# A change to a kernel

A Trainium2 kernel in raw Bass. Each change is traced through the code before it is run; then its result is given, and at the end why.

## The inputs

From the reference program:

~~~python
D_MODEL = 1024
BATCH = 1
SEQ = 1024
DEPTH = 1
DEC_BATCH = 8
DEC_SEQ = 8
PAST_LEN = 8192
PAGE_SIZE = 128
CONV_DIM = D_MODEL // 2
CONV_W = 3
GLA_HEADS = 4
GLA_DK = D_MODEL // 2
GLA_DV = D_MODEL
GLA_HEAD_K = GLA_DK // GLA_HEADS
GLA_HEAD_V = GLA_DV // GLA_HEADS
GLA_GATE_RANK = 16
GLA_GATE_TAU = 16.0
GLA_CHUNK = 16
PEER_HEADS = 8
PEER_NKEYS = 128
PEER_EXPERTS = PEER_NKEYS * PEER_NKEYS
PEER_QDIM = 256
PEER_HALF = PEER_QDIM // 2
PEER_TOPK = 16
PEER_BLOCK = 128
N_MOD = 6
EPS = 1e-6
IN_SIZES = (CONV_DIM, CONV_DIM, CONV_DIM, GLA_DK, GLA_DK, GLA_DV, GLA_DV, D_MODEL, D_MODEL, GLA_GATE_RANK)
W_IN_COLS = sum(IN_SIZES)
kernel_name = "hybrid_conv_gla_peer_decoder_step"
_drawn_inputs = setup_inputs
def setup_inputs(seed: int = 0) -> dict:
    key = jax.random.key(seed)
    ks = jax.random.split(key, 26)
    def nrm(k, shape, scale):
        return jax.random.normal(k, shape, jnp.float32) * scale
    def gain(k, width):
        return 1.0 + nrm(k, (DEPTH, width), 0.05)
    return {
        'x_prompt': nrm(ks[0], (BATCH, SEQ, D_MODEL), 1.0),
        'x_sample': nrm(ks[1], (DEC_BATCH, DEC_SEQ, D_MODEL), 1.0),
        'c_prompt': nrm(ks[2], (BATCH, D_MODEL), 1.0),
        'c_sample': nrm(ks[3], (DEC_BATCH, D_MODEL), 1.0),
        'state_conv': nrm(ks[4], (DEPTH, DEC_BATCH, CONV_W - 1, CONV_DIM), 1.0),
        'state_gla': nrm(ks[5], (DEPTH, DEC_BATCH, GLA_HEADS, GLA_HEAD_K, GLA_HEAD_V), 1.0),
        'norm_mix_pre': gain(ks[6], D_MODEL),
        'norm_mix_post': gain(ks[7], D_MODEL),
        'norm_ffn_pre': gain(ks[8], D_MODEL),
        'norm_ffn_post': gain(ks[9], D_MODEL),
        'w_ada': nrm(ks[10], (DEPTH, D_MODEL, N_MOD * D_MODEL), 0.5 * D_MODEL ** -0.5),
        'b_ada': nrm(ks[11], (DEPTH, N_MOD * D_MODEL), 0.02),
        'w_in': nrm(ks[12], (DEPTH, D_MODEL, W_IN_COLS), D_MODEL ** -0.5),
        'conv_w': nrm(ks[13], (DEPTH, CONV_W, CONV_DIM), CONV_W ** -0.5),
        'conv_b': nrm(ks[14], (DEPTH, CONV_DIM), 0.02),
        'w_alpha': nrm(ks[15], (DEPTH, GLA_GATE_RANK, GLA_DK), GLA_GATE_RANK ** -0.5),
        'b_alpha': nrm(ks[16], (DEPTH, GLA_DK), 0.1),
        'gla_norm_w': gain(ks[17], GLA_DV),
        'w_proj_a': nrm(ks[18], (DEPTH, CONV_DIM, D_MODEL), CONV_DIM ** -0.5),
        'w_proj_b': nrm(ks[19], (DEPTH, GLA_DV, D_MODEL), GLA_DV ** -0.5),
        'w_out': nrm(ks[20], (DEPTH, D_MODEL, D_MODEL), D_MODEL ** -0.5),
        'peer_wq': nrm(ks[21], (DEPTH, D_MODEL, PEER_HEADS * PEER_QDIM), D_MODEL ** -0.5),
        'peer_subkeys': nrm(ks[22], (DEPTH, PEER_HEADS, 2, PEER_NKEYS, PEER_HALF), PEER_HALF ** -0.5),
        'peer_u': nrm(ks[23], (DEPTH, PEER_EXPERTS, D_MODEL), D_MODEL ** -0.5),
        'peer_v': nrm(ks[24], (DEPTH, PEER_EXPERTS, D_MODEL), PEER_HEADS ** -0.5),
    }
def setup_inputs(seed=0):
    import zlib
    import numpy as np
    out = dict(_drawn_inputs(seed))
    spreads = {}
    factors = {'norm_ffn_post': 3.907, 'conv_b': 2.772}
    for name, (base, spread) in spreads.items():
        noise = np.random.default_rng([zlib.crc32(name.encode()), seed]).standard_normal(out[name].shape)
        drawn = base * np.exp(spread * noise) if base else spread * noise
        out[name] = __import__('jax').numpy.asarray(drawn.astype(out[name].dtype))
    for name, factor in factors.items():
        out[name] = (out[name] * factor).astype(out[name].dtype)
    return out
~~~

## The kernel

This version passes the check below. Parts that the changes do not touch are left out, as marked.

~~~python
import numpy as np
import concourse.bass as bass
from concourse import mybir
from concourse.alu_op_type import AluOpType as ALU
from contextlib import ExitStack
F32 = mybir.dt.float32
F32R = mybir.dt.float32r
BF16 = mybir.dt.bfloat16
U32 = mybir.dt.uint32
ACT = mybir.ActivationFunctionType
AX = mybir.AxisListType
P = 128
D = 1024
KD = D // P
SEQ = 1024
NSEQ, LSEQ = 8, 8
T = SEQ + NSEQ * LSEQ
NC = 1 + NSEQ
NT = -(-T // P)
TAIL = T - (NT - 1) * P
# ... lines 21 to 23 left out
CW = 3
# ... lines 25 to 28 left out
PH, NK, TOPK = 8, 128, 16
HK = PH * TOPK
GR = 32
# ... lines 32 to 34 left out
    def __init__(self, eng, sem, base=0):
        self.eng, self.sem, self.base, self.n = eng, sem, base, 0
    def __call__(self, ins, passed=None):
# ... lines 38 to 42 left out
def rows(t):
    return P if t < NT - 1 else TAIL
# ... lines 45 to 64 left out
class Scope:
# ... lines 66 to 75 left out
    def sb(self, name, shape, dt=F32):
        return self.tensors.enter_context(self.nc.sbuf_tensor(f"{self.name}_{name}", shape, dt))
    def ps(self, name, shape):
        return self.tensors.enter_context(self.nc.psum_tensor(f"{self.name}_{name}", shape, F32))
    def sem(self, name):
        self.sems.append(self.nc.alloc_semaphore(f"{self.name}_{name}"))
        return self.sems[-1]
# ... lines 83 to 92 left out
def split(nc, pool, hi, lo, raw, high, low, count):
    nc.gpsimd.tensor_copy(hi, raw).then_inc(high, 1)
    pool.wait_ge(high, count)
    nc.gpsimd.tensor_tensor(lo, raw, hi.bitcast(F32), ALU.subtract).then_inc(low, 1)
def norm_squares(nc, act, s, src, sq, ready=None, chunks=range(KD)):
# ... lines 98 to 116 left out
def norm_sems(sc, tag=""):
# ... lines 118 to 136 left out
        step(nc.vector.scalar_tensor_tensor(out=x[:, k, 0:SEQ], in0=tmp[:, 0:SEQ], scalar=gain[:, k, 0:1],
                                            in1=x[:, k, 0:SEQ], op0=ALU.mult, op1=ALU.add))
        nc.vector.tensor_tensor(x[:, k, SEQ:T], x[:, k, SEQ:T], tmp[:, SEQ:T], ALU.add).then_inc(done, 1)
def condition_phase(nc, A, G):
    with Scope(nc, "cond") as sc:
# ... lines 142 to 157 left out
        sig, silu, w_used, r_out, t_mm, mod_out, own, ready, done, high, low = (sc.sem(n) for n in (
            "sig silu w_used r_out t_mm mod_out own ready done high low").split())
        ns = norm_sems(sc)
        PS = G["PS"]
# ... lines 162 to 249 left out
                step(nc.vector.tensor_tensor(G["gate"][:, n], seg(gate), g(2 * n + 1), ALU.mult))
# ... lines 251 to 253 left out
def heads_phase(nc, A, G):
    with Scope(nc, "gla") as sc:
# ... lines 256 to 258 left out
        h_hi, h_lo, PS = G["h_hi"], G["h_lo"], G["PS"]
# ... lines 260 to 279 left out
        S = sc.sb("S", [P, DV])
# ... lines 281 to 295 left out
        M = {n: sc.sem(n) for n in names}
# ... lines 297 to 299 left out
        tiles = [(t, rows(t), 0 if t < NT - 1 else 1) for t in range(NT)]
# ... lines 301 to 356 left out
                    pool.sem_inc(M["passed"], 1)
# ... lines 358 to 360 left out
            pe.sem_inc(M["r_mm"], 6)
            pe.sem_inc(M["v_mm"], NT)
# ... lines 363 to 439 left out
                    nc.tensor.transpose(PS[:, 5, 0:DK], K[:, LV, :], G["ident"][:, :]).then_inc(M["t_mm"], 1)
# ... lines 441 to 546 left out
        def _(dve):
# ... lines 548 to 555 left out
            with dve.Fori(0, H) as i:
                step = Steps(dve, M["own"], OWN * i + 1)
# ... lines 558 to 632 left out
                for e in range(2):
                    step(nc.vector.tensor_tensor(r[:, e, :], r[:, e, :], sg[:, e, :], ALU.mult))
                    nc.vector.scalar_tensor_tensor(out=o[:, e, :], in0=o[:, e, :], scalar=gnorm[:, bass.ds(2 * i + e, 1)],
                                                   in1=r[:, e, :], op0=ALU.mult, op1=ALU.mult).then_inc(M["normed"], 1)
                dve.wait_ge(M["normed"], 2 * i + 2)
                assert step.n == OWN
class Weights:
    def __init__(self, sc, blocks, used, sources):
# ... lines 641 to 643 left out
        self.high, self.low, self.passed = sc.sem("w_high"), sc.sem("w_low"), sc.sem("w_passed")
        self.landed = [sc.sem(f"w_in{b}") for b in range(blocks)]
    def bring(self, sp, steps, between=None):
        def step(i, later=True):
            for b, src in enumerate(self.sources):
                if later:
                    sp.wait_ge(self.low, self.n * (i - 1) + b + 1)
                nk = src(0).shape[1]
                sp.dma_start(self.raw[:, b, 0:nk], src(i)).then_inc(self.landed[b], 16)
        step(0, later=False)
# ... lines 654 to 657 left out
    def first_highs(self, nc, act):
        for b, src in enumerate(self.sources):
            nk = src(0).shape[1]
            act.wait_ge(self.landed[b], 16)
            nc.scalar.activation(self.hi[:, b, 0:nk], self.raw[:, b, 0:nk], ACT.Copy).then_inc(self.high, 1)
    def first_lows(self, nc, dve):
        for b, src in enumerate(self.sources):
            nk = src(0).shape[1]
            dve.wait_ge(self.high, b + 1)
            nc.vector.tensor_tensor(self.lo[:, b, 0:nk], self.raw[:, b, 0:nk], self.hi[:, b, 0:nk].bitcast(F32),
                                    ALU.subtract).then_inc(self.low, 1)
    def split(self, nc, pool, steps):
        pool.wait_ge(self.low, self.n)
        with pool.Fori(1, steps) as i:
            for b, src in enumerate(self.sources):
                nk = src(0).shape[1]
                pool.wait_ge(self.landed[b], 16 * i + 16)
                sem, first, more = self.used(b)
                pool.wait_ge(sem, more * (i - 1) + first)
                pool.sem_inc(self.passed, 1)
                split(nc, pool, self.hi[:, b, 0:nk], self.lo[:, b, 0:nk], self.raw[:, b, 0:nk], self.high, self.low,
                      self.n * i + b + 1)
# ... lines 680 to 682 left out
def split_inputs(nc, sc, tag, hi, lo, raw, source, chunks):
    slots = raw.shape[1]
    landed = [sc.sem(f"{tag}_in{b}") for b in range(slots)]
    high, low = sc.sem(f"{tag}_high"), sc.sem(f"{tag}_low")
# ... lines 687 to 691 left out
    def highs(act):
        for k in range(chunks):
            act.wait_ge(landed[k % slots], 16 * (k // slots) + 16)
            nc.scalar.activation(hi[:, k, :], raw[:, k % slots, :], ACT.Copy).then_inc(high, 1)
    def lows(dve):
        for k in range(chunks):
            dve.wait_ge(high, k + 1)
            nc.vector.tensor_tensor(lo[:, k, :], raw[:, k % slots, :], hi[:, k, :].bitcast(F32), ALU.subtract).then_inc(low, 1)
    return fetch, highs, lows, low
def conv_phase(nc, A, G):
    with Scope(nc, "conv") as sc:
        NB = 6
        PS = G["PS"]
# ... lines 705 to 711 left out
        small_in, c_mm, h_mm, b_mm, c_out, u_out, b_out, conv_out, own, saved = (sc.sem(n) for n in (
# ... lines 713 to 716 left out
        OPS = 3 + 2 * CW
# ... lines 718 to 732 left out
        def _(pe):
            with pe.Fori(0, CC // 2) as i:
                for n in range(NB):
# ... lines 736 to 742 left out
                    for last in w.project(nc, pe, 2 * i + c, kind, sets(n), G["h_hi"], G["h_lo"]):
                        last.then_inc((c_mm, h_mm, b_mm)[kind], 1)
        @block.scalar
        def _(act):
            act.sem_inc(b_out, 3)
            w.first_highs(nc, act)
            with act.Fori(0, CC // 2) as i:
                for n in (0, 2, 3, 5):
# ... lines 751 to 756 left out
                    for b, (t0, m) in enumerate(TB):
                        act.wait_ge(mm, 6 * i + 3 * c + b + 1)
                        nc.scalar.activation(dst[:, t0:t0 + m], sets(n)[b][:, 0:m], ACT.Copy).then_inc(out, 1)
        @block.vector
        def _(dve):
# ... lines 762 to 767 left out
            with dve.Fori(0, CC // 2) as i:
                step = Steps(dve, own, 2 * OPS * i + 1)
                for c in range(2):
                    ch = bass.ds(2 * i + c, 1)
                    step(nc.vector.tensor_copy(us[:, :, 0:CW - 1], past[:, ch].rearrange("p a s w -> p (a s) w")))
                    for b, (t0, m) in enumerate(TB):
                        dve.wait_ge(h_mm, 6 * i + 3 * c + b + 1)
# ... lines 775 to 795 left out
                    nc.vector.tensor_tensor(a_in[:, ch].rearrange("p a t -> p (a t)"), y[:, :], bg[:, :],
                                            ALU.mult).then_inc(conv_out, 1)
                    dve.wait_ge(conv_out, 2 * i + c + 2)
                    assert step.n == OPS * (c + 1)
def gate_phase(nc, A, G):
    with Scope(nc, "side") as sc:
        PS = G["PS"]
        sig = sc.sb("sig", [P, 2, 2, T])
        mm, out, free = (sc.sem(n) for n in "mm out free".split())
        saved = [sc.sem(f"saved{b}") for b in range(2)]
# ... lines 806 to 843 left out
def merge_phase(nc, A, G):
    with Scope(nc, "merge") as sc:
        PS, merged = G["PS"], G["merged"]
# ... lines 847 to 851 left out
        mm, part, done = (sc.sem(n) for n in "mm part done".split())
        sig_in = sc.sem("sig_in")
# ... lines 854 to 881 left out
        def _(dve):
# ... lines 883 to 885 left out
            with dve.Fori(0, KD) as i:
                dve.wait_ge(sig_in, 16 * i + 16)
                for n in range(2):
                    for b, (t0, m) in enumerate(TB):
                        dve.wait_ge(mm, 6 * i + 3 * n + b + 1)
                        nc.vector.tensor_tensor(parts[:, n, t0:t0 + m], sets(n)[b][:, 0:m], sig[:, n, t0:t0 + m],
                                                ALU.mult).then_inc(part, 1)
                dve.wait_ge(part, 6 * i + 12)
                nc.vector.tensor_tensor(merged[:, bass.ds(i, 1)].rearrange("p a t -> p (a t)"), parts[:, 0, :], parts[:, 1, :],
                                        ALU.add).then_inc(done, 1)
# ... lines 896 to 898 left out
        self.first, self.second, self.n = first, second, n
# ... lines 900 to 902 left out
def out_phase(nc, A, G):
    with Scope(nc, "out") as sc:
        NB = 2
        PS, merged = G["PS"], G["merged"]
# ... lines 907 to 911 left out
        x_in, mm, m_out, own, saved, high, low = (sc.sem(n) for n in "x_in mm m_out own saved high low".split())
        x2_done, h2_done = sc.sem("x2_done"), sc.sem("h2_done")
# ... lines 914 to 948 left out
        def _(act):
            act.sem_inc(m_out, 6)
            for k in range(KD):
                if k == KD // 2:
                    w.first_highs(nc, act)
                nc.scalar.activation(m_hi[:, k, :], merged[:, k, :], ACT.Copy).then_inc(high, 1)
            with act.Fori(0, KD // NB) as i:
                for n in range(NB):
                    for b, (t0, q) in enumerate(TB):
                        act.wait_ge(mm, 6 * i + 3 * n + b + 1)
                        nc.scalar.activation(m[:, bass.ds(2 * i + n, 1), t0:t0 + q].rearrange("p a t -> p (a t)"),
                                             sets(n)[b][:, 0:q], ACT.Copy).then_inc(m_out, 1)
# ... lines 961 to 967 left out
            for k in range(KD):
                act.wait_ge(h2_done, k + 1)
                nc.scalar.activation(m_hi[:, k, :], m[:, k, :], ACT.Copy).then_inc(high, 1)
        @block.vector
        def _(dve):
            step = Steps(dve, own)
            for k in range(KD):
# ... lines 975 to 977 left out
                nc.vector.tensor_tensor(m_lo[:, k, :], merged[:, k, :], m_hi[:, k, :].bitcast(F32),
                                        ALU.subtract).then_inc(low, 1)
# ... lines 980 to 984 left out
def stream_weights(sp, steps, w, w_in, used, sources):
    for b, src in enumerate(sources):
        sp.dma_start(w[:, b, 0:src(0).shape[1]], src(0)).then_inc(w_in[b], 16)
    with sp.Fori(1, steps) as i:
        for b, src in enumerate(sources):
            mm, first, more = used(b)
            sp.wait_ge(mm, more * (i - 1) + first)
            sp.dma_start(w[:, b, 0:src(0).shape[1]], src(i)).then_inc(w_in[b], 16)
def keys_phase(nc, A, G):
    with Scope(nc, "keys") as sc:
        NB = 2
        PS = G["PS"]
# ... lines 997 to 1004 left out
        w_in = [sc.sem(f"w_in{b}") for b in range(NB)]
        sub_in, q_mm, q_out, s_mm, s_out, own, listed, passed, high, low, q_free, passed_pool = (sc.sem(n) for n in (
            "sub_in q_mm q_out s_mm s_out own listed passed high low q_free passed_pool").split())
        kept = sc.sem("kept")
# ... lines 1009 to 1013 left out
        OPS = 5
        @block.sync
        def _(sp):
            stream_weights(sp, PH, w, w_in, lambda b: (low, b + 1, NB), [lambda i, b=b: A["w_query"][2 * i + b] for b in range(NB)])
            sp.wait_ge(listed, 2 * PH + 2)
# ... lines 1019 to 1022 left out
        def _(pe):
            pe.wait_ge(sub_in, 16)
            with pe.Fori(0, PH) as i:
                for n in range(NB):
                    pe.wait_ge(low, NB * i + n + 1)
# ... lines 1028 to 1039 left out
        def _(pool):
            pool.wait_ge(low, NB)
            with pool.Fori(1, PH) as i:
                for n in range(NB):
                    pool.wait_ge(w_in[n], 16 * i + 16)
                    pool.wait_ge(q_free, NB * i + n + 1)
# ... lines 1046 to 1048 left out
        def _(act):
# ... lines 1050 to 1052 left out
            for n in range(NB):
                act.wait_ge(w_in[n], 16)
                nc.scalar.activation(w_hi[:, n], w[:, n], ACT.Copy).then_inc(high, 1)
            with act.Fori(0, PH) as i:
                for n in range(NB):
                    for b, (t0, m) in enumerate(TB):
                        act.wait_ge(q_mm, 6 * i + 3 * n + b + 1)
                        nc.scalar.activation(qT[:, n, t0:t0 + m], sets(n)[b][:, 0:m], ACT.Copy).then_inc(q_out, 1)
                    act.sem_inc(q_free, 1)
                for n in range(NB):
                    act.wait_ge(s_mm, 2 * i + n + 1)
                    act.wait_ge(listed, 2 * i + n + 1)
                    nc.scalar.activation(s1[:, n, 0:NT - 1, :], pairbank(n), ACT.Copy).then_inc(s_out, 1)
                    nc.scalar.activation(s1[0:TAIL, n, NT - 1, :], lone(n), ACT.Copy).then_inc(s_out, 1)
        @block.vector
        def _(dve):
            dve.sem_inc(listed, 2)
            for n in range(NB):
                dve.wait_ge(high, n + 1)
                nc.vector.tensor_tensor(w_lo[:, n], w[:, n], w_hi[:, n].bitcast(F32), ALU.subtract).then_inc(low, 1)
# ... lines 1073 to 1075 left out
            with dve.Fori(0, PH) as i:
                for n in range(NB):
                    step = Steps(dve, own, OPS * (NB * i + n) + 2)
                    dve.wait_ge(s_out, 4 * i + 2 * n + 6)
                    dve.sem_inc(passed, 1)
# ... lines 1081 to 1095 left out
                    for dst, src in ((G["best"], best), (G["place"], place)):
                        last = nc.vector.tensor_copy(dst[:, 0:NT - 1, side, :].rearrange("p t a k -> p t (a k)"), src[:, 0:NT - 1, :])
                        last = nc.vector.tensor_copy(dst[0:TAIL, NT - 1, side, :].rearrange("p a k -> p (a k)"), src[0:TAIL, NT - 1, :])
                    step(last)
                    dve.sem_inc(listed, 1)
def token_order(t):
    groups = rows(t) // GR
    return [(c, j) for c in range(GR) for j in range(groups)]
# ... lines 1104 to 1341 stand in the diff
                sv = best[:, t].rearrange("p (h s) k -> p h s k", s=2)
                si = place[:, t].rearrange("p (h s) k -> p h s k", s=2)
                if part == 0:
                    step(nc.vector.tensor_tensor(sums[:].rearrange("p h (a b) -> p h a b", a=TOPK),
                                                 sv[:, :, 0, :, None].broadcast_to([P, PH, TOPK, TOPK]),
                                                 sv[:, :, 1, None, :].broadcast_to([P, PH, TOPK, TOPK]), ALU.add), M["passed"])
                    for hh in range(PH):
                        last = nc.vector.max(top[:, hh, 0:8], sums[:, hh, :])
                    step(last, M["passed"])
                    for hh in range(PH):
                        nc.vector.max_index(at[:, hh, 0:8], top[:, hh, 0:8], sums[:, hh, :])
                        last = nc.vector.match_replace(sums2[:, hh, :], top[:, hh, 0:8], sums[:, hh, :], LOWEST)
                    step(last, M["passed"])
                if part == 1:
                    for hh in range(PH):
                        last = nc.vector.max(top[:, hh, 8:16], sums2[:, hh, :])
                    step(last, M["passed"])
                    for hh in range(PH):
                        last = nc.vector.max_index(at[:, hh, 8:16], top[:, hh, 8:16], sums2[:, hh, :])
                    step(last)
                    nc.vector.tensor_tensor(diff[:], top[:], top[:, :, 0:1].broadcast_to([P, PH, TOPK]),
                                            ALU.subtract).then_inc(M["d_out"], 1)
                    atf = at[:].rearrange("p h k -> p (h k)")
                    step(nc.vector.tensor_scalar(half[0][:, :], atf, 4, None, ALU.logical_shift_right))
                    step(nc.vector.tensor_scalar(half[1][:, :], atf, TOPK - 1, None, ALU.bitwise_and))
                    for n in range(2):
                        step(nc.vector.tensor_copy(halff[n][:, :], half[n][:, :]))
                if part in (2, 3):
                    n = part - 2
                    step(nc.vector.tensor_tensor(eq, halff[n][:, :, None].broadcast_to([P, HK, TOPK]),
# ... lines 1372 to 1434 stand in the diff
        x, acc = sc.sb("x", [P, KD, T]), sc.sb("acc", [P, KD, T])
        sq = sc.sb("sq", [P, 2, T])
        root, tmp = sc.sb("root", [P, T]), sc.sb("tmp", [P, T])
        x_in, acc_in, own, done, saved = (sc.sem(n) for n in "x_in acc_in own done saved".split())
        ns = norm_sems(sc)
# ... lines 1440 to 1442 left out
        def _(sp):
            sp.dma_start(acc[:], A["peer"]).then_inc(acc_in, 16)
# ... lines 1445 to 1466 left out
        G = {"PS": top.ps("PS", [P, 8, 512])}
# ... lines 1468 to 1490 left out
def blocks_of(w):
    k, n = w.shape
    return np.ascontiguousarray(w.reshape(k // P, P, n // P, P).transpose(2, 1, 0, 3))
def arrange(i):
    i = {k: np.asarray(v) for k, v in i.items()}
    sizes = (D // 2, D // 2, D // 2, H * DK, H * DK, H * DV, H * DV, D, D, RANK)
    cuts = np.cumsum((0,) + sizes)
    part = [i["w_in"][0][:, a:b] for a, b in zip(cuts[:-1], cuts[1:])]
    bg, cg, hin, q, k, v, r, ga, gb = (blocks_of(p) for p in part[:9])
# ... lines 1500 to 1506 stand in the diff
        "ada_bias": chunked(i["b_ada"][0]),
        "gains": chunked(np.concatenate([i["norm_mix_pre"], i["norm_mix_post"], i["norm_ffn_pre"], i["norm_ffn_post"]])),
        "w_ada": i["w_ada"][0].reshape(KD, P, 12, 512).transpose(2, 1, 0, 3),
        "w_low": part[9].reshape(KD, P, RANK).transpose(1, 0, 2),
        "w_alpha": np.concatenate([i["w_alpha"][0], i["b_alpha"]]),
        "gla_norm": chunked(i["gla_norm_w"][0]),
        "seq_rows": seq_rows, "mask_sums": sums, "mask_pairs": pairs,
        "w_heads": np.stack([q, k, v[0::2], v[1::2], r[0::2], r[1::2]], 1),
        "state": i["state_gla"][0].transpose(1, 2, 0, 3),
        "conv_w": chunked(i["conv_w"][0]), "conv_b": chunked(i["conv_b"][0]),
        "conv_state": chunked(i["state_conv"][0]).transpose(0, 3, 1, 2),
        "w_conv": np.stack([cg, hin, bg], 1),
        "w_gate_ab": np.stack([ga, gb], 1),
# ... lines 1520 to 1527 stand in the diff
         "out_gla_p": (H, DK, DV), "out_gla_s": (H, DK, NSEQ, DV)}
_SCRATCH = {"ob": (H, P, 2, T), "a_in": (P, CC, T), "sig": (KD, P, 2, T), "x2": (P, KD, T), "h2": (P, KD, T), "peer": (P, KD, T), "best": (P, NT, 2 * PH, TOPK), "place": (P, NT, 2 * PH, TOPK)}
def kernel(**inputs):
    import concourse.bacc as bacc
    from concourse.bass_utils import run_bass_kernel_spmd
    nc = bacc.Bacc("TRN2", target_bir_lowering=False, num_devices=1)
    arrays, A = {}, {}
    for name, a in arrange(inputs).items():
        arrays[f"in_{name}"] = a
        A[name] = nc.dram_tensor(f"in_{name}", a.shape, F32, kind="ExternalInput").ap()
    for name, shape in _OUTS.items():
        A[name] = nc.dram_tensor(name, shape, F32, kind="ExternalOutput").ap()
    for name, shape in _SCRATCH.items():
        A[name] = nc.dram_tensor(f"scratch_{name}", shape, F32, kind="Internal").ap()
# ... lines 1542 to 1549 left out
~~~

## The check

Each version is built for the chip and then run in the instruction-level simulator with its race detector on. The run must end, and the outputs must be finite and agree with the reference within bounds. A version can fail by a data race, a semaphore race, a deadlock, NaN or inf, wrong values, a read of memory that it has not written, or a refusal by the build. The simulator fills memory that was never written with NaN and refuses most reads of bytes that still belong to an earlier tile.

## Change 1, to the kernel above

~~~diff
--- before.py
+++ after.py
@@ -1104,238 +1104,209 @@
 def gather_phase(nc, A, G):
     with Scope(nc, "peer") as sc:
         PS = G["PS"]
-        NUV, NZ, ND, BT = 11, 3, 4, 4
-        uv = sc.sb("uv", [P, NUV, 2 * D])
+        NU, NV, NZ, BT = 8, 12, 3, 4
+        u, v = sc.sb("u", [P, NU, D]), sc.sb("v", [P, NV, D])
         best, place = sc.sb("best", [P, NT, 2 * PH, TOPK]), sc.sb("place", [P, NT, 2 * PH, TOPK])
         zw = sc.sb("zw", [P, NZ * BT, 2 * GR - 1])
-        dots, ge = sc.sb("dots", [P, ND, BT]), sc.sb("ge", [P, ND, BT])
+        dots, ge, w = sc.sb("dots", [P, 2, HK]), sc.sb("ge", [P, HK]), sc.sb("w", [P, HK])
+        wT = sc.sb("wT", [P, 2, P])
         sums, sums2 = sc.sb("sums", [P, PH, TOPK * TOPK]), sc.sb("sums2", [P, PH, TOPK * TOPK])
         top, at = sc.sb("top", [P, PH, TOPK]), sc.sb("at", [P, PH, TOPK], U32)
         half = [sc.sb(f"half{n}", [P, HK], U32) for n in range(2)]
         halff = [sc.sb(f"halff{n}", [P, HK]) for n in range(2)]
         eq = sums2[:].rearrange("p h (k a) -> p (h k) a", a=TOPK)
-        route = sc.sb("route", [P, 3, HK])
-        routeT = sc.sb("routeT", [P, 2, 3, P])
-        idx = sc.sb("idx", [P, 2, P], U32)
+        pair = sc.sb("pair", [P, 2, HK])
+        gate = sc.sb("gate", [P, 2, HK])
+        expert = sc.sb("expert", [P, HK])
+        idx, idxT = sc.sb("idx", [P, 2, HK], U32), sc.sb("idxT", [P, 2, P], U32)
         diff, total = sc.sb("diff", [P, PH, TOPK]), sc.sb("total", [P, PH])
         h = sc.sb("h", [P, KD, P])
-        first, second = sc.sb("first", [P, KD, P], BF16), sc.sb("second", [P, KD, P])
-        third = sc.sb("third", [P, KD, P], BF16)
-        hp = sc.sb("hp", [P, KD, P // GR, 3, GR], BF16)
-        hT = sc.sb("hT", [3 * GR, 2, P // GR, D], BF16)
-        sel, sel_in = sc.sb("sel", [3 * GR, GR, P], BF16), sc.sb("sel_in", [3 * GR, GR])
-        ident = sc.sb("ident", [P, P], BF16)
+        hT = sc.sb("hT", [P, 2, D])
         y, yT = sc.sb("y", [P, D]), sc.sb("yT", [P, KD, P])
-        names = ("lists_in sel_landed ready zeros own passed d_out e_out r_mm r_out idx_set h_in h_one h_two h_three h_four "
-                 "x_mm x_out spread dotted gelled weighed v_mm y_out y_mm yT_out y_saved").split()
+        names = ("lists_in zeros own passed d_out e_out n_mm n_set idx_set h_in h_mm h_out "
+                 "dotted gelled weighed w_mm w_out spread v_mm y_out y_mm yT_out y_saved").split()
         M = {n: sc.sem(n) for n in names}
-        uv_in = [sc.sem(f"uv_in{b}") for b in range(NUV)]
+        u_in = [sc.sem(f"u_in{b}") for b in range(NU)]
+        v_in = [sc.sem(f"v_in{b}") for b in range(NV)]
         block = sc.block()
-        OPS = 18
+        OPS = 19
         tiles = range(NT)
         order = [token_order(t) for t in tiles]
         before = [sum(len(order[q]) for q in range(t)) for t in tiles]
         per = [len(order[t]) // BT for t in tiles]
         batches = [sum(per[:t]) for t in tiles]
         row = lambda c, j: j * GR + c
+        NB = P // BT
         @block.sync
         def _(sp):
             sp.dma_start(best[:], A["best"]).then_inc(M["lists_in"], 16)
             sp.dma_start(place[:], A["place"]).then_inc(M["lists_in"], 16)
-            sp.dma_start(sel_in[:], A["sel"]).then_inc(M["sel_landed"], 16)
             for t in tiles:
                 if t:
-                    sp.wait_ge(M["h_four"], t)
+                    sp.wait_ge(M["h_mm"], 2 * t)
                 sp.dma_start(h[:, :, 0:rows(t)], A["h2"][:, :, t * P:t * P + rows(t)]).then_inc(M["h_in"], 16)
-                if t:
-                    sp.wait_ge(M["yT_out"], 2 * t)
-                    sp.dma_start(A["peer"][:, :, (t - 1) * P:t * P], yT[:]).then_inc(M["y_saved"], 16)
-            sp.wait_ge(M["yT_out"], 2 * NT)
-            sp.dma_start(A["peer"][:, :, (NT - 1) * P:T], yT[:, :, 0:TAIL]).then_inc(M["y_saved"], 16)
+                if t >= 2:
+                    sp.wait_ge(M["yT_out"], 2 * (t - 1))
+                    sp.dma_start(A["peer"][:, :, (t - 2) * P:(t - 1) * P], yT[:]).then_inc(M["y_saved"], 16)
+            for t in (NT - 2, NT - 1):
+                sp.wait_ge(M["yT_out"], 2 * t + 2)
+                sp.dma_start(A["peer"][:, :, t * P:t * P + rows(t)], yT[:, :, 0:rows(t)]).then_inc(M["y_saved"], 16)
             sp.wait_ge(M["y_saved"], 16 * NT)
         @block.gpsimd
         def _(pool):
             nc.gpsimd.memset(zw[:], 0.0).then_inc(M["zeros"], 1)
-            def remainder(t):
-                m = rows(t)
-                pool.wait_ge(M["h_one"], t + 1)
-                nc.gpsimd.tensor_tensor(second[:, :, 0:m], h[:, :, 0:m], first[:, :, 0:m], ALU.subtract).then_inc(M["h_two"], 1)
-            def last_piece(t):
-                m = rows(t)
-                pool.wait_ge(M["h_three"], t + 1)
-                pool.wait_ge(M["h_two"], t + 1)
-                nc.gpsimd.tensor_tensor(hp[:, :, 0:m // GR, 2, :], second[:, :, 0:m].rearrange("p k (j c) -> p k j c", c=GR),
-                                        third[:, :, 0:m].rearrange("p k (j c) -> p k j c", c=GR),
-                                        ALU.subtract).then_inc(M["h_four"], 1)
-            remainder(0)
-            last_piece(0)
-            for t in tiles:
-                pool.wait_ge(M["idx_set"], t + 1)
-                for i, (c, j) in enumerate(order[t]):
-                    n = before[t] + i
-                    if n >= NUV:
-                        pool.wait_ge(M["v_mm"], (n - NUV) // BT + 1)
-                    nc.gpsimd.indirect_dma_start(out=uv[:, n % NUV, :], out_offset=None, in_=A["uv"],
-                                                 in_offset=bass.IndirectOffsetOnAxis(ap=idx[:, t % 2, row(c, j):row(c, j) + 1], axis=0)
-                                                 ).then_inc(uv_in[n % NUV], 16)
-                    if i == 44 and t + 1 < NT:
-                        remainder(t + 1)
-                    if i == 64 and t + 1 < NT:
-                        last_piece(t + 1)
+            def fetch_u(t, s):
+                n = HK * t + s
+                if n >= NU:
+                    pool.wait_ge(M["dotted"], n - NU + 1)
+                nc.gpsimd.indirect_dma_start(out=u[0:rows(t), n % NU, :], out_offset=None, in_=A["u"],
+                                             in_offset=bass.IndirectOffsetOnAxis(ap=idx[0:rows(t), t % 2, s:s + 1], axis=0)
+                                             ).then_inc(u_in[n % NU], 16)
+            def fetch_v(t, i):
+                c, j = order[t][i]
+                n = before[t] + i
+                if n >= NV:
+                    pool.wait_ge(M["v_mm"], (n - NV) // BT + 1)
+                nc.gpsimd.indirect_dma_start(out=v[:, n % NV, :], out_offset=None, in_=A["v"],
+                                             in_offset=bass.IndirectOffsetOnAxis(ap=idxT[:, t % 2, row(c, j):row(c, j) + 1], axis=0)
+                                             ).then_inc(v_in[n % NV], 16)
+            for t in range(NT + 1):
+                if t < NT:
+                    pool.wait_ge(M["idx_set"], t + 1)
+                    pool.wait_ge(M["n_set"], t + 1)
+                for n in range(P):
+                    if t < NT:
+                        fetch_u(t, n)
+                    if t and n < len(order[t - 1]):
+                        fetch_v(t - 1, n)
         @block.tensor
         def _(pe):
-            def turn(t):
+            def turn(t, e):
                 m = rows(t)
-                pe.wait_ge(M["h_four"], t + 1)
-                pe.wait_ge(M["h_three"], t + 1)
-                for j in range(m // GR):
-                    for e in range(2):
-                        n = 2 * (4 * t + j) + e
-                        pe.wait_ge(M["x_out"], n)
-                        for k in range(KD // 2):
-                            last = nc.tensor.matmul(PS[0:3 * GR, 6, k * P:(k + 1) * P],
-                                                    hp[:, e * KD // 2 + k, j].rearrange("p n c -> p (n c)"), ident[:, :],
-                                                    start=True, stop=True)
-                        last.then_inc(M["x_mm"], 1)
-            def routes(t):
+                pe.wait_ge(M["h_in"], 16 * t + 16)
+                pe.wait_ge(M["h_out"], 2 * (t - 1) + e + 1 if t else 0)
+                for k in range(KD // 2):
+                    last = nc.tensor.transpose(PS[0:m, e, k * P:(k + 1) * P], h[:, e * KD // 2 + k, 0:m], G["ident"][:, :])
+                last.then_inc(M["h_mm"], 1)
+            def names_turned(t):
+                m = rows(t)
                 pe.wait_ge(M["own"], OPS * t + OPS)
-                pe.wait_ge(M["r_out"], t)
-                pe.wait_ge(M["yT_out"], max(2 * (t - 1), 0))
-                for n in range(3):
-                    last = nc.tensor.transpose(PS[:, 7, n * P:(n + 1) * P], route[:, n, :], G["ident"][:, :])
-                last.then_inc(M["r_mm"], 1)
-            def spread(t, i):
-                c, j = order[t][i]
-                n = before[t] + i
-                if n >= 2:
-                    pe.wait_ge(M["dotted"], n - 1)
-                for e in range(2):
-                    last = nc.tensor.matmul(PS[:, 2 * (n % 2) + e, :], sel[:, c, :], hT[:, t % 2, j, e * 512:(e + 1) * 512],
-                                            start=True, stop=True)
-                last.then_inc(M["spread"], 1)
+                pe.wait_ge(M["n_set"], t)
+                nc.tensor.transpose(PS[:, 6, 0:m], expert[0:m, :], G["ident"][0:m, 0:m]).then_inc(M["n_mm"], 1)
+            def weights_turned(t):
+                m = rows(t)
+                pe.wait_ge(M["weighed"], t + 1)
+                pe.wait_ge(M["w_out"], t)
+                nc.tensor.transpose(PS[:, 6, P:P + m], w[0:m, :], G["ident"][0:m, 0:m]).then_inc(M["w_mm"], 1)
             def gathered(t, q):
-                pe.wait_ge(M["weighed"], batches[t] + q + 1)
+                pe.wait_ge(M["spread"], batches[t] + q + 1)
                 if q == 0:
                     pe.wait_ge(M["y_out"], t)
                 for e in range(2):
                     for i in range(BT * q, BT * q + BT):
                         c, j = order[t][i]
                         n = before[t] + i
+                        if e == 0:
+                            pe.wait_ge(v_in[n % NV], 16 * (n // NV) + 16)
                         z = n % (NZ * BT)
                         last = nc.tensor.matmul(PS[j * GR:(j + 1) * GR, 4 + e, :], zw[:, z, GR - 1 - c:2 * GR - 1 - c],
-                                                uv[:, n % NUV, D + e * 512:D + (e + 1) * 512],
+                                                v[:, n % NV, e * 512:(e + 1) * 512],
                                                 start=(c == 0), stop=(c == GR - 1), skip_group_check=True)
                 last.then_inc(M["v_mm"], 1)
-            def back(t):
+            def back(t, e):
                 m = rows(t)
                 pe.wait_ge(M["y_out"], t + 1)
-                pe.wait_ge(M["r_out"], min(t + 2, NT))
-                for e in range(2):
-                    pe.wait_ge(M["yT_out"], 2 * t + e)
-                    for k in range(KD // 2):
-                        last = nc.tensor.transpose(PS[:, 7, k * P:k * P + m], y[0:m, (e * 4 + k) * P:(e * 4 + k + 1) * P],
-                                                   G["ident"][0:m, 0:m])
-                    last.then_inc(M["y_mm"], 1)
-            pe.wait_ge(M["ready"], 2)
-            routes(0)
-            turn(0)
-            pe.wait_ge(M["x_out"], 2 * 4)
-            for t in tiles:
-                for q in range(per[t]):
-                    spread(t, BT * q)
-                    spread(t, BT * q + 1)
-                    if q:
-                        gathered(t, q - 1)
-                    elif t:
-                        gathered(t - 1, per[t - 1] - 1)
-                    spread(t, BT * q + 2)
-                    spread(t, BT * q + 3)
-                    if q == 2 and t:
-                        back(t - 1)
+                pe.wait_ge(M["yT_out"], 2 * (t - 1) + e + 1 if t else 0)
+                for k in range(KD // 2):
+                    last = nc.tensor.transpose(PS[:, (3, 7)[e], k * P:k * P + m], y[0:m, (e * 4 + k) * P:(e * 4 + k + 1) * P],
+                                               G["ident"][0:m, 0:m])
+                last.then_inc(M["y_mm"], 1)
+            names_turned(0)
+            for e in range(2):
+                turn(0, e)
+            for t in range(NT + 1):
+                for q in range(NB):
+                    if t and q == 0:
+                        weights_turned(t - 1)
+                    if t and q < per[t - 1]:
+                        gathered(t - 1, q)
+                    if t > 1 and q in (2, 3):
+                        back(t - 2, q - 2)
                     if t + 1 < NT:
-                        if q == 16:
-                            turn(t + 1)
-                        if q == 26:
-                            routes(t + 1)
-                        if q == per[t] - 1:
-                            pe.wait_ge(M["x_out"], 2 * (4 * (t + 1) + rows(t + 1) // GR))
-            gathered(NT - 1, per[NT - 1] - 1)
-            back(NT - 1)
+                        if q in (8, 10):
+                            turn(t + 1, (q - 8) // 2)
+                        if q == 24:
+                            names_turned(t + 1)
+            for e in range(2):
+                back(NT - 1, e)
         @block.scalar
         def _(act):
-            act.wait_ge(M["sel_landed"], 16)
-            nc.scalar.activation(sel[:], sel_in[:, :, None].broadcast_to([3 * GR, GR, P]), ACT.Copy).then_inc(M["ready"], 1)
-            nc.scalar.activation(ident[:, :], G["ident"][:, :], ACT.Copy).then_inc(M["ready"], 1)
-            def pieces(t):
+            def turned(t, e):
                 m = rows(t)
-                act.wait_ge(M["h_in"], 16 * t + 16)
-                if t:
-                    act.wait_ge(M["x_mm"], 8 * t)
-                nc.scalar.activation(first[:, :, 0:m], h[:, :, 0:m], ACT.Copy)
-                nc.scalar.activation(hp[:, :, 0:m // GR, 0, :], h[:, :, 0:m].rearrange("p k (j c) -> p k j c", c=GR),
-                                     ACT.Copy).then_inc(M["h_one"], 1)
-            def second_piece(t):
-                m = rows(t)
-                act.wait_ge(M["h_two"], t + 1)
-                nc.scalar.activation(third[:, :, 0:m], second[:, :, 0:m], ACT.Copy)
-                nc.scalar.activation(hp[:, :, 0:m // GR, 1, :], second[:, :, 0:m].rearrange("p k (j c) -> p k j c", c=GR),
-                                     ACT.Copy).then_inc(M["h_three"], 1)
-            def turned(t):
-                for j in range(rows(t) // GR):
-                    for e in range(2):
-                        act.wait_ge(M["x_mm"], 2 * (4 * t + j) + e + 1)
-                        nc.scalar.activation(hT[:, t % 2, j, e * 512:(e + 1) * 512], PS[0:3 * GR, 6, :],
-                                             ACT.Copy).then_inc(M["x_out"], 1)
+                act.wait_ge(M["h_mm"], 2 * t + e + 1)
+                if t >= 2:
+                    act.wait_ge(M["dotted"], HK * (t - 1))
+                nc.scalar.activation(hT[0:m, t % 2, e * 512:(e + 1) * 512], PS[0:m, e, :], ACT.Copy).then_inc(M["h_out"], 1)
             def soft(t):
                 act.wait_ge(M["d_out"], t + 1)
                 nc.scalar.activation(diff[:], diff[:], ACT.Exp).then_inc(M["e_out"], 1)
-            def routed(t):
-                act.wait_ge(M["r_mm"], t + 1)
-                nc.scalar.activation(routeT[:, t % 2], PS[:, 7, 0:3 * P].rearrange("p (n t) -> p n t", n=3),
-                                     ACT.Copy).then_inc(M["r_out"], 1)
+            def gelu(t):
+                m = rows(t)
+                act.wait_ge(M["dotted"], HK * (t + 1))
+                act.wait_ge(M["weighed"], t)
+                nc.scalar.activation(ge[0:m, :], dots[0:m, t % 2, :], ACT.Gelu_apprx_tanh).then_inc(M["gelled"], 1)
+            def weights(t):
+                m = rows(t)
+                act.wait_ge(M["w_mm"], t + 1)
+                nc.scalar.activation(wT[:, t % 2, 0:m], PS[:, 6, P:P + m], ACT.Copy).then_inc(M["w_out"], 1)
+            def spread(t, q):
+                n = batches[t] + q
+                if q == 0:
+                    act.wait_ge(M["w_out"], t + 1)
+                if n >= NZ:
+                    act.wait_ge(M["v_mm"], n - NZ + 1)
+                c, j = order[t][BT * q]
+                cs = BT // (rows(t) // GR)
+                z = BT * (n % NZ)
+                nc.scalar.activation(zw[:, z:z + BT, GR - 1].rearrange("p (c j) -> p c j", c=cs),
+                                     wT[:, t % 2, 0:rows(t)].rearrange("p (j c) -> p c j", c=GR)[:, c:c + cs, :],
+                                     ACT.Copy).then_inc(M["spread"], 1)
             def emptied(t):
                 m = rows(t)
                 act.wait_ge(M["v_mm"], batches[t] + per[t])
                 if t:
                     act.wait_ge(M["y_mm"], 2 * t)
                 nc.scalar.activation(y[0:m, :], PS[0:m, 4:6, :].rearrange("p b d -> p (b d)"), ACT.Copy).then_inc(M["y_out"], 1)
-            def returned(t):
+            def returned(t, e):
                 m = rows(t)
-                for e in range(2):
-                    act.wait_ge(M["y_mm"], 2 * t + e + 1)
-                    if t and e == 0:
-                        act.wait_ge(M["y_saved"], 16 * t)
-                    nc.scalar.activation(yT[:, 4 * e:4 * e + 4, 0:m],
-                                         PS[:, 7, :].rearrange("p (k t) -> p k t", k=4)[:, :, 0:m], ACT.Copy).then_inc(M["yT_out"], 1)
-            pieces(0)
-            second_piece(0)
+                act.wait_ge(M["y_mm"], 2 * t + e + 1)
+                if t and e == 0:
+                    act.wait_ge(M["y_saved"], 16 * t)
+                nc.scalar.activation(yT[:, 4 * e:4 * e + 4, 0:m],
+                                     PS[:, (3, 7)[e], :].rearrange("p (k t) -> p k t", k=4)[:, :, 0:m], ACT.Copy).then_inc(M["yT_out"], 1)
+            act.wait_ge(M["zeros"], 1)
             soft(0)
-            routed(0)
-            turned(0)
-            for t in tiles:
-                for q in range(per[t]):
-                    n = batches[t] + q
-                    act.wait_ge(M["dotted"], BT * n + BT)
-                    if n >= ND:
-                        act.wait_ge(M["weighed"], n - ND + 1)
-                    nc.scalar.activation(ge[:, n % ND, :], dots[:, n % ND, :], ACT.Gelu_apprx_tanh).then_inc(M["gelled"], 1)
-                    if q == 0 and t:
-                        emptied(t - 1)
-                    if q == 2 and t:
-                        returned(t - 1)
+            for e in range(2):
+                turned(0, e)
+            for t in range(NT + 1):
+                if t:
+                    gelu(t - 1)
+                    weights(t - 1)
+                    if t > 1:
+                        emptied(t - 2)
+                for q in range(NB):
+                    if t and q < per[t - 1]:
+                        spread(t - 1, q)
+                    if t > 1 and q in (3, 4):
+                        returned(t - 2, q - 3)
                     if t + 1 < NT:
-                        if q == 6:
-                            pieces(t + 1)
-                        if q == 12:
-                            second_piece(t + 1)
-                        if q == 16:
-                            turned(t + 1)
-                        if q == 12:
+                        if q in (9, 11):
+                            turned(t + 1, (q - 9) // 2)
+                        if q == 14:
                             soft(t + 1)
-                        if q == 26:
-                            routed(t + 1)
             emptied(NT - 1)
-            returned(NT - 1)
+            for e in range(2):
+                returned(NT - 1, e)
         @block.vector
         def _(dve):
             def pick(t, part, step):
@@ -1372,63 +1343,52 @@
                                                  G["iota"][:, None, 0:TOPK].broadcast_to([P, HK, TOPK]), ALU.is_equal))
                     e4 = eq.rearrange("p (h k) a -> p h k a", h=PH)
                     step(nc.vector.tensor_tensor(e4, e4, si[:, :, n, None, :].broadcast_to([P, PH, TOPK, TOPK]), ALU.mult))
-                    if n == 0 and t:
-                        dve.wait_ge(M["r_mm"], t)
-                    step(nc.vector.tensor_reduce(route[:, n, :], eq, AX.X, ALU.add))
+                    step(nc.vector.tensor_reduce(pair[:, n, :], eq, AX.X, ALU.add))
                 if part == 3:
                     dve.wait_ge(M["e_out"], t + 1)
                     step(nc.vector.tensor_reduce(total[:, :], diff[:], AX.X, ALU.add))
                     step(nc.vector.reciprocal(total[:, :], total[:, :]))
-                    step(nc.vector.tensor_tensor(route[:, 2, :].rearrange("p (h k) -> p h k", h=PH), diff[:],
+                    step(nc.vector.tensor_tensor(gate[:, t % 2, :].rearrange("p (h k) -> p h k", h=PH), diff[:],
                                                  total[:, :, None].broadcast_to([P, PH, TOPK]), ALU.mult))
-            def places(t):
-                dve.wait_ge(M["r_out"], t + 1)
-                nc.vector.scalar_tensor_tensor(out=idx[:, t % 2, :], in0=routeT[:, t % 2, 0, :], scalar=float(NK),
-                                               in1=routeT[:, t % 2, 1, :], op0=ALU.mult, op1=ALU.add).then_inc(M["idx_set"], 1)
-            def weigh(t, q):
-                n = batches[t] + q
-                dve.wait_ge(M["gelled"], n + 1)
-                if n >= NZ:
-                    dve.wait_ge(M["v_mm"], n - NZ + 1)
-                c, j = order[t][BT * q]
-                cs = BT // (rows(t) // GR)
-                gate = routeT[:, t % 2, 2, 0:rows(t)].rearrange("p (j c) -> p c j", c=GR)[:, c:c + cs, :]
-                z = BT * (n % NZ)
-                nc.vector.tensor_tensor(zw[:, z:z + BT, GR - 1].rearrange("p (c j) -> p c j", c=cs),
-                                        ge[:, n % ND, :].rearrange("p (c j) -> p c j", c=cs), gate,
-                                        ALU.mult).then_inc(M["weighed"], 1)
+                    if t:
+                        dve.wait_ge(M["n_mm"], t)
+                    step(nc.vector.scalar_tensor_tensor(out=expert[:, :], in0=pair[:, 0, :], scalar=float(NK),
+                                                        in1=pair[:, 1, :], op0=ALU.mult, op1=ALU.add))
+                    nc.vector.tensor_copy(idx[:, t % 2, :], expert[:, :]).then_inc(M["idx_set"], 1)
+            def named(t):
+                m = rows(t)
+                dve.wait_ge(M["n_mm"], t + 1)
+                nc.vector.tensor_copy(idxT[:, t % 2, 0:m], PS[:, 6, 0:m]).then_inc(M["n_set"], 1)
+            def weigh(t):
+                m = rows(t)
+                dve.wait_ge(M["gelled"], t + 1)
+                dve.wait_ge(M["w_mm"], t)
+                nc.vector.tensor_tensor(w[0:m, :], ge[0:m, :], gate[0:m, t % 2, :], ALU.mult).then_inc(M["weighed"], 1)
             dve.wait_ge(M["lists_in"], 32)
             step = Steps(dve, M["own"], 0)
             for part in range(4):
                 pick(0, part, step)
             assert step.n == OPS
-            places(0)
-            dve.wait_ge(M["zeros"], 1)
+            named(0)
             for t in tiles:
                 step = Steps(dve, M["own"], OPS * (t + 1))
-                for q in range(per[t]):
-                    for e in range(BT):
-                        n = before[t] + BT * q + e
-                        dve.wait_ge(uv_in[n % NUV], 16 * (n // NUV) + 16)
-                        dve.wait_ge(M["spread"], n + 1)
-                        u = uv[:, n % NUV, 0:D]
-                        d = (batches[t] + q) % ND
-                        if e == 0 and batches[t] + q >= ND:
-                            dve.wait_ge(M["gelled"], batches[t] + q - ND + 1)
-                        nc.vector.tensor_tensor_reduce(u, u, PS[:, 2 * (n % 2):2 * (n % 2) + 2, :].rearrange("p b d -> p (b d)"),
-                                                       1.0, 0.0, ALU.mult, ALU.add, dots[:, d, e:e + 1]).then_inc(M["dotted"], 1)
-                        if e == 0:
-                            if q:
-                                weigh(t, q - 1)
-                            elif t:
-                                weigh(t - 1, per[t - 1] - 1)
+                m = rows(t)
+                for s in range(HK):
+                    n = HK * t + s
+                    if s == 0:
+                        dve.wait_ge(M["h_out"], 2 * t + 2)
+                    dve.wait_ge(u_in[n % NU], 16 * (n // NU) + 16)
+                    nc.vector.tensor_tensor_reduce(u[0:m, n % NU, :], u[0:m, n % NU, :], hT[0:m, t % 2, :],
+                                                   1.0, 0.0, ALU.mult, ALU.add, dots[0:m, t % 2, s:s + 1]).then_inc(M["dotted"], 1)
+                    if s == 1 and t:
+                        weigh(t - 1)
                     if t + 1 < NT:
-                        if q in (3, 8, 13, 18):
-                            pick(t + 1, (q - 3) // 5, step)
-                        if q == 28:
-                            places(t + 1)
+                        if s in (12, 28, 44, 60):
+                            pick(t + 1, (s - 12) // 16, step)
+                        if s == 104:
+                            named(t + 1)
                 assert step.n in (0, OPS)
-            weigh(NT - 1, per[NT - 1] - 1)
+            weigh(NT - 1)
 def final_phase(nc, A, G):
     with Scope(nc, "fin") as sc:
         PS = G["PS"]
@@ -1500,7 +1460,6 @@
     x = np.concatenate([i["x_prompt"].reshape(SEQ, D), i["x_sample"].reshape(NSEQ * LSEQ, D)]).T
     sums, pairs = chunk_masks()
     seq_rows = (np.arange(TAIL)[:, None] // LSEQ == np.arange(NSEQ)[None, :]).astype(np.float32)
-    sel = (np.arange(3 * GR)[:, None] % GR == np.arange(GR)[None, :]).astype(np.float32)
     a = {
         "x": x.reshape(KD, P, T),
         "cond": chunked(np.concatenate([i["c_prompt"], i["c_sample"]])).transpose(0, 2, 1),
@@ -1520,8 +1479,7 @@
         "w_proj_a": blocks_of(i["w_proj_a"][0]), "w_proj_b": blocks_of(i["w_proj_b"][0]),
         "w_out": blocks_of(i["w_out"][0]), "w_query": blocks_of(i["peer_wq"][0]),
         "subkeys": i["peer_subkeys"][0].reshape(2 * PH, NK, P).transpose(2, 0, 1),
-        "uv": np.concatenate([i["peer_u"][0], i["peer_v"][0]], 1),
-        "sel": sel,
+        "u": i["peer_u"][0], "v": i["peer_v"][0],
     }
     return {n: np.ascontiguousarray(v) for n, v in a.items()}
 _OUTS = {"out_y": (P, KD, T), "out_conv_p": (P, CC, CW - 1), "out_conv_s": (P, CC, NSEQ, CW - 1),
~~~

### Trace

1. Hunks in order.
- Buffers: `uv` becomes `u` (8 slots) and `v` (12 slots). The three-piece bf16 path and `sel` go. New are `w`, `wT`, `pair`, `gate`, `expert`, `idxT`; `dots`, `ge` and `hT` are reshaped; OPS goes 18 to 19.
- sync: `h` waits on `h_mm`, and `peer` stores run two tiles late.
- gpsimd: `fetch_u(t, n)` interleaves with `fetch_v(t - 1, n)`.
- tensor: `turn` uses banks 0 and 1, `names_turned` bank 6 columns 0:m, `weights_turned` bank 6 columns 128:128+m, `gathered` banks 4 and 5, `back` banks 3 and 7.
- scalar: `turned`, `gelu`, `weights`, `spread`, `emptied`, `returned`.
- vector: dot products per slot, `named`, `weigh`; `pick` writes `pair`, `gate`, `expert`, `idx`.
- host: `u` and `v` are separate inputs and `sel` is gone.

2. Space. `u` takes 32768 bytes per partition and `v` 49152, together 81920 against 90112 for the old `uv`. The removed bf16 buffers (`hT` 16384, `sel` 8192, `hp` 6144) exceed the new small ones (`hT` 8192, `idxT` 1024, `wT` 1024, `gate` 1024 and so on). The phase shrinks, so space is no concern.

3. Step count. Part 0 makes 3 steps. Part 1 makes 2 plus 2 plus 2, which is 6. Parts 2 and 3 make 3 each, part 3 adds total, reciprocal and gate, and `expert` adds one: 3+6+6+3+1 = 19. The assertion and `pe.wait_ge(M["own"], OPS * t + OPS)` agree.

4. u slots. Fetch n=8 waits `dotted` >= 1, and dot 0 has then read slot 0. Fetch n=128 (tile 1, s=0) waits 121, which is dot 120 on slot 0. The DVE waits `16 * (n // NU) + 16`, or 272 for n=128. In the last tile n=1151 uses slot 7, rows 0:64. Each increment of a slot's semaphore follows the wait on the earlier one, so no semaphore race arises here.

5. `idx` parity. `pick(t+1, 3)` at s=60 of loop t writes `idx[:, (t+1) % 2]`. Its old readers are `fetch_u(t-1, ·)`. The DVE waited on `u_in` for all 128 of them during loop t-1, so this pair is ordered.

6. PSUM bank 6 has three users. The PE writes names, the DVE reads them in `named`, the PE writes weights, and ACT reads them. `weights_turned(t)` waits `weighed` >= t+1, and `weigh(t)` follows `named(t+1)` on the DVE. `names_turned(2)` at q=24 of trip 1 follows `gathered(0, 24)`, which waits `spread`, issued after ACT's `weights(0)` and its `w_out` wait. No two engines meet in the bank.

7. Banks 0 and 1 are copied to `hT` before reuse through `h_out`. `turned(2)` waits `dotted` >= 128, which means tile 0's dots are complete. `h` reloads for tile 1 after `h_mm` >= 2. Banks 4 and 5 are held by `y_out`, while 3 and 7 are held by `yT_out`.

8. Progress. In PE trip 1, `weights_turned(0)` needs `weigh(0)` at s=1 of loop 1. The pool issues `fetch_u(1, 0)` and `fetch_u(1, 1)` without needing `v_mm`. `fetch_v(0, 12)` needs `v_mm` >= 1, which then comes. At s=60 the DVE waits `e_out` >= 3, given by ACT at q=14; that needs v rows up to about 47, whose issue needs dots only to about 39 in the tile. At s=104 `named(2)` needs `n_mm` >= 3, from the PE after q=24 (v tokens 96 to 99, already issued). No cycle appears.

9. `dots` and `gate` parity. `dots[:, 0]` is rewritten in loop 2, and `weigh(0)` at s=1 of loop 1 waited `gelled` >= 1. `gate[:, 0]` is rewritten at s=60 of loop 1, after `weigh(0)` on the same engine with many stepped waits between. Both close.

10. `idxT` parity. Does a reader of the old names remain when `named(t+1)` writes? `named` writes `idxT[:, t % 2, 0:m]`, and DVE loop 1 calls `named(2)` at s=104, into slot 0. The pool's trip 1 runs `fetch_u(1, n)` then `fetch_v(0, n)`, and `fetch_v(0, n)` reads `idxT[:, 0, row(c, j):...]`. These are the same slot in the same trip. In loop 0, `named(1)` writes slot 1 and no v gather has begun, so the first meeting is in loop 1.

11. What orders them? The DVE at s=104 has waited for `fetch_u(1, 104)`, whose predecessors in pool order include `fetch_v(0, 103)`, by issue only. `named(2)` itself waits only `n_mm` >= 3. The PE gives it after `gathered(0, 24)`, which waits `v_in` for tokens 0 to 99. Tokens 100 to 127 have no wait on the way to `named(2)`.

12. Can the reverse order close it, with the late gathers finished first by other waits? Token 112 has n=112 >= 12, so its gather waits `v_mm` >= (112-12)//4+1 = 26, given by `gathered(0, 25)`. The PE issues that after `names_turned(2)`. The gather of token 112 is therefore issued only after the transpose that releases `named(2)` was issued, and it has no order against the DVE write. `fetch_u(1, 112)`, n=240, waits `dotted` >= 233, which is the dot at s=104, before `named(2)`.

13. Later tokens fare worse. `fetch_u(1, 113)`, n=241, waits `dotted` >= 234, the dot at s=105, issued after `named(2)`. So `fetch_v(0, 113)` and on read column names of tile 2 instead of tile 0. `named(2)` covers columns 0:128, so every pending column is hit: token 112 is c=28, j=0, column 28. The Trainium skill says engines order only through semaphores, and no semaphore links `v_in` or a pool signal to this write. The same repeats in loops 2 to 7.

14. Remaining places. `v` reuse is held by `v_mm`. `zw` columns are held by `v_mm` >= n-3+1 with three batches. `wT[:, t % 2]` is rewritten by ACT two tiles later, after a `w_mm` wait that follows the PE's `spread` waits for that tile. In the tail, batches take two c and two j (cs=2), matching `token_order`; only rows 0:64 of `hT` and `w` are read there.

15. Weighing. One fault was found, present in every steady tile: the DVE write of `idxT` in `named(t+1)` against the pool's gathers `fetch_v(t-1, ·)` of about tokens 104 to 127. Tokens around 112 are unordered with it, and the later ones would take wrong names. The detector should report the unordered pair in loop 1, before outputs are compared; wrong values would be the second form.

Verdict before the run: it fails with a data race (chance of passing: 4 in 100).

### Result

The version failed with a data race.

~~~text
RaceCondition: Single-core race (core 0)
WRITE(peer_idxT) without proper synchronization with prior op READ(peer_idxT) that updates peer_v_in8 to 144, but this WRITE only waited on peer_v_in8 >= 128 since its last clear or decrement (64 increments before that are not counted).
Prior Instruction I-6664 :  PL DMACopy out=[dt.float32@peer_v_set+8192:[[12288, 128], [1, 1024]]] in=[dt.float32@in_v_set:[[1024, 16384], [1, 1024]], dt.uint32@peer_idxT_set+26:[[256, 128], [1, 1]], R[Pool_last_index_6662]] queue=qPoolDynamic mode=Copy oob_is_err=True cce_op=AluOpType.bypass single_packet=False ant_dge_precooked=False  update:S[peer_v_in8]+=16
Current Instruction I-19564 : DVE TensorCopy wait:S[peer_n_mm]>=3 out=[dt.uint32@peer_idxT_set:[[256, 128], [1, 128]]] in=[dt.float32@all_PS_set+3072:[[4096, 128], [1, 128]]]  update:S[peer_n_set]++1
~~~

## Trying a fix

Steps 10 to 13 already found this fault. The reader of `peer_idxT` updating `peer_v_in8` to 144 gathers token n=104 (slot 8, ninth use) at tile 0's column 13; the writer, waiting `peer_n_mm` >= 3, is `named(2)`, known only to follow 128. A third `idxT` slot separates them.

~~~diff
--- before.py
+++ after.py
@@ -1119,5 +1119,5 @@
         gate = sc.sb("gate", [P, 2, HK])
         expert = sc.sb("expert", [P, HK])
-        idx, idxT = sc.sb("idx", [P, 2, HK], U32), sc.sb("idxT", [P, 2, P], U32)
+        idx, idxT = sc.sb("idx", [P, 2, HK], U32), sc.sb("idxT", [P, 3, P], U32)
         diff, total = sc.sb("diff", [P, PH, TOPK]), sc.sb("total", [P, PH])
         h = sc.sb("h", [P, KD, P])
@@ -1169,5 +1169,5 @@
                     pool.wait_ge(M["v_mm"], (n - NV) // BT + 1)
                 nc.gpsimd.indirect_dma_start(out=v[:, n % NV, :], out_offset=None, in_=A["v"],
-                                             in_offset=bass.IndirectOffsetOnAxis(ap=idxT[:, t % 2, row(c, j):row(c, j) + 1], axis=0)
+                                             in_offset=bass.IndirectOffsetOnAxis(ap=idxT[:, t % 3, row(c, j):row(c, j) + 1], axis=0)
                                              ).then_inc(v_in[n % NV], 16)
             for t in range(NT + 1):
@@ -1359,5 +1359,5 @@
                 m = rows(t)
                 dve.wait_ge(M["n_mm"], t + 1)
-                nc.vector.tensor_copy(idxT[:, t % 2, 0:m], PS[:, 6, 0:m]).then_inc(M["n_set"], 1)
+                nc.vector.tensor_copy(idxT[:, t % 3, 0:m], PS[:, 6, 0:m]).then_inc(M["n_set"], 1)
             def weigh(t):
                 m = rows(t)
~~~

With three slots `named(t + 1)` replaces the names of tile t-2. The PE waited on `v_in` for all of that tile's gathers before `names_turned(t + 1)`, whose `n_mm` the DVE awaits. No wait is added, so no new deadlock can arise, and `idxT` grows by only 512 bytes per partition. The main risk is a second fault that this early report hid, in a later tile, the tail or the values; the other counts recount cleanly. Chance of passing: 88 in 100.

The patched version passed the check.

The pass shows the fault gone and bears out that three slots suffice with no wait added; the patched version was not run on a chip. The patch cures it and gives up no overlap, only 512 bytes per partition. The cause's "at tile 0's column 13" is false: token 104 has c = 26 and j = 0, so its column is 26, as `+26` says. No printed line shows another place to mend: `idx` keeps two slots behind the `u_in` waits.

## Why change 1 failed

A slot's overwrite by another engine needs a wait that covers its last reader; the code and the message bear this out. Before the change the DVE's own `uv_in` waits covered every gather that read the old slot.

A chip would be harmed: `named(2)` stands ahead of the dot that `fetch_u(1, 113)` awaits, on VectorE, whose queue the Trainium skill calls strict FIFO, so `fetch_v(0, 113)` to `fetch_v(0, 127)` would use tile 2's names (not run).

The trace in hindsight. Steps 10 to 13 decided it. One clause is too wide: step 13 says that no semaphore links `v_in` or a pool signal to this write, but `n_mm` carries the PE's `v_in` waits for tokens 0 to 99, and the dot at s = 104 waits `u_in` for `fetch_u(1, 104)`; neither covers the late gathers. Step 11 is too wide as well where it lets tokens 100 to 103 follow "by issue only", with no wait on the way. The pool queues them before `fetch_u(1, 104)`, and each SDMA engine's increment lands only after every earlier write from that engine, the increments of these gathers included, so the `u_in` wait of the dot at s = 104 covers their reads of `idxT`. The reader that the message names is token 104, the first one queued after `fetch_u(1, 104)`. Tokens 113 to 127 are ordered, but on the wrong side of the write. The repeat in loop 7 is narrower than in loop 1: `named(8)` writes only columns 0:64, so pending tokens with j = 2 or 3 keep their names. Recounted and holding: OPS = 3 + 6 + 6 + 4 = 19, `dotted` 233 against 234, and `v_mm` >= 26 for token 112. The patched version keeps the lines behind them, and its pass settles for the simulator the doubts on progress, bank 6, `dots`, `gate` and `wT`. No second fault was named.

To carry over. When a change makes one queue consume an index buffer a tile later than before, recount its slots: find the last gather that reads the slot and check that the overwrite's wait chain covers that gather, not merely an earlier batch of the same tile.
